# A change to a kernel

A Trainium2 kernel in Tile for eight cores. Each change is traced through the code before it is run; then its result is given, and at the end why.

## The inputs

From the reference program:

~~~python
D_MODEL = 2048
BATCH = 1
SEQ = 256
DEPTH = 1
CHUNK = 64
N_BRANCH = 4
BRANCH_WIDTH = D_MODEL // 2
POOL_WIDTH = BRANCH_WIDTH
POOL_WINDOWS = (2, 4, 8, 16)
POOL_GROUP = POOL_WIDTH // len(POOL_WINDOWS)
SSD_INNER = BRANCH_WIDTH
SSD_HEADDIM = 64
SSD_HEADS = SSD_INNER // SSD_HEADDIM
SSD_STATE = 128
SSD_GROUPS = 4
SSD_HPG = SSD_HEADS // SSD_GROUPS
SSD_CONV = 4
SSD_CONV_DIM = SSD_INNER + 2 * SSD_GROUPS * SSD_STATE
SSD_NORM_GROUPS = SSD_GROUPS
HGRN_KDIM = 128
HGRN_HEADS = BRANCH_WIDTH // HGRN_KDIM
HGRN_VDIM = BRANCH_WIDTH // HGRN_HEADS
HGRN_KEY_WIDTH = HGRN_HEADS * HGRN_KDIM
HGRN_VAL_WIDTH = HGRN_HEADS * HGRN_VDIM
MEM_TOKENS = 256
MEM_HEADS = 4
MEM_WIDTH = BRANCH_WIDTH
MEM_HEAD_DIM = MEM_WIDTH // MEM_HEADS
IN_SPLITS = (POOL_WIDTH, SSD_INNER, SSD_CONV_DIM, SSD_HEADS,
             HGRN_KEY_WIDTH, HGRN_KEY_WIDTH, HGRN_VAL_WIDTH, HGRN_VAL_WIDTH,
             MEM_WIDTH, N_BRANCH * D_MODEL)
IN_COLS = sum(IN_SPLITS)
N_EXPERTS = 64
~~~

The reference program's inputs, by name, type and shape, before any split over the cores:

~~~text
x: bfloat16 [1, 256, 2048]
mem: bfloat16 [1, 256, 2048]
w_in: bfloat16 [1, 2048, 17424]
conv_w: bfloat16 [1, 4, 2048]
conv_b: bfloat16 [1, 2048]
dt_bias: bfloat16 [1, 16]
a_log: bfloat16 [1, 16]
d_skip: bfloat16 [1, 16]
ssd_norm: bfloat16 [1, 1024]
pool_w: bfloat16 [1, 4, 256, 256]
pool_scale: bfloat16 [1, 1024]
hgrn_lb: bfloat16 [1, 1024]
hgrn_norm: bfloat16 [1, 128]
w_mem_kv: bfloat16 [1, 2048, 2048]
w_branch: bfloat16 [1, 4, 1024, 2048]
w_o: bfloat16 [1, 2048, 2048]
ln1_g: bfloat16 [1, 2048]
ln1_b: bfloat16 [1, 2048]
w_router: bfloat16 [1, 2048, 64]
router_bias: bfloat16 [1, 64]
w_exp_gate: bfloat16 [1, 64, 2048, 256]
w_exp_up: bfloat16 [1, 64, 2048, 256]
w_exp_down: bfloat16 [1, 64, 256, 2048]
w_sh_gate: bfloat16 [1, 2048, 256]
w_sh_up: bfloat16 [1, 2048, 256]
w_sh_down: bfloat16 [1, 256, 2048]
ln2_g: bfloat16 [1, 2048]
ln2_b: bfloat16 [1, 2048]
~~~

## The kernel

This version passes the check below. Parts that the changes do not touch are left out, as marked.

~~~python
import numpy as np
import concourse.bass as bass
from concourse import mybir
# ... lines 4 to 9 stand in the diff
AX = mybir.AxisListType
GROUPS = [list(range(8))]
CORES = ("core_a", "core_b", "hbm")
ALPHA = 2.0 ** 0.25
# ... lines 14 to 19 stand in the diff
        "w_branch": (None, None, None, CORES),
        "w_o": (None, CORES, None),
        "w_exp_gate": (None, CORES, None, None),
        "w_exp_up": (None, CORES, None, None),
        "w_exp_down": (None, CORES, None, None),
# ... lines 25 to 31 left out
def _consts(nc):
    c = {}
    eye = np.eye(128, dtype=np.float32)
    c["idb"] = nc.inline_tensor(_bf16(eye), name="c_idb")
    c["idh"] = nc.inline_tensor(eye.astype(np.float16), name="c_idh")
# ... lines 37 to 39 left out
    for m in LEVELS[1:]:
        same = (s // (2 * m)) == (t // (2 * m))
        masks.append(same & ((s // m) % 2 == 0) & ((t // m) % 2 == 1))
    masks.append(((s // 4) == (t // 4)) & (s <= t))
# ... lines 44 to 50 left out
    st = np.zeros((128, 2, 128), np.float32)
    st[:, 0, :] = (s < t)
    st[:, 1, :] = 1.0
    c["strict"] = nc.inline_tensor(_bf16(st), name="c_strict")
    A = np.zeros((4, 128, 2, 256), np.float32)
    for gi, w in enumerate((2, 4, 8, 16)):
# ... lines 57 to 63 left out
    io = np.broadcast_to(np.arange(CAP, dtype=np.float32)[None, :], (128, CAP)).copy()
    c["iota"] = nc.inline_tensor(io, name="c_iota")
    return c
def kernel(tc, ins, outs):
    nc = tc.nc
    C = _consts(nc)
    pid = nc.partition_id()
    V, S, G, T = nc.vector, nc.scalar, nc.gpsimd, nc.tensor
    out = outs[0][0]
    with tc.manual_schedule(engines={mybir.EngineType.PE}), tc.sbuf_pool(name="cst", bufs=1) as cp, tc.sbuf_pool(name="wts", bufs=12) as wp, \
            tc.sbuf_pool(name="act", bufs=1) as ap, \
            tc.psum_pool(name="pb", bufs=6) as pb, tc.psum_pool(name="pbig", bufs=2) as pbig:
        def bank(dt=F32, cols=512):
            return pb.tile([128, cols], dt, name="bank")
# ... lines 78 to 80 left out
        big = []
        def after(a, b, sync=True):
            tc.add_manual_dep(a.ins, b.ins.name,
                              mybir.DependencyInfo(mybir.DependencyClass.Sync if sync else mybir.DependencyClass.NoSync,
                                                   mybir.DependencyReason.DATA), reason="order")
        def bigload(out_, in_):
            ins_ = nc.sync.dma_start(out=out_, in_=in_)
            if len(big) >= INFLIGHT:
# ... lines 89 to 104 stand in the diff
        nc.scalar.dma_start(out=idb[:], in_=C["idb"][:])
        x_sb = wslot()[:, 0:4096].rearrange("p (t d) -> p t d", t=2)
        xr = ins["x"][0].rearrange("(t p) d -> p t d", p=128)
        for h in range(2):
            bigload(x_sb[:, :, h * 1024:(h + 1) * 1024], xr[:, :, h * 1024:(h + 1) * 1024])
# ... lines 110 to 113 left out
        for i in range(4):
            w = wslot()
            wv = w[:].rearrange("p (k c) -> p k c", k=4)
            if i == 0:
                for hk in range(2):
                    bigload(wv[:, 2 * hk:2 * hk + 2], wir[:, 2 * hk:2 * hk + 2, bass.ds(col0, 1040)])
            else:
                bigload(wv, wir[:, i * 4:(i + 1) * 4, bass.ds(col0, 1040)])
            wA.append(wv)
        m_sb = wslot()[:, 0:4096].rearrange("p (t d) -> p t d", t=2)
        bigload(m_sb, ins["mem"][0].rearrange("(t p) d -> p t d", p=128))
        head = pid // 2
        wkr = ins["w_mem_kv"][0].rearrange("(k p) c -> p k c", p=128)
        w_k = load3(wkr[:, :, bass.ds(head * 256, 256)], 16)
        n_wv = len(big)
        w_v = load3(wkr[:, :, bass.ds(head * 256 + 1024, 256)], 16)
        w_q = load3(wir[:, :, bass.ds(head * 256 + 8208, 256)], 16)
        n_g0 = len(big)
        w_g = [load3(wir[:, :, bass.ds(pid * 256 + 9232 + n * 2048, 256)], 16) for n in range(4)]
        wr = cp.tile([128, 16, 64], BF, name="wr")
        bigload(wr[:], ins["w_router"][0].rearrange("(k p) c -> p k c", p=128))
        pws = wslot()
        pwt = pws[:, 0:2048].rearrange("p (g j c) -> p g j c", g=4, j=2)
        bigload(pwt.rearrange("p g j c -> p (g j) c"), ins["pool_w"][0].rearrange("g (j p) c -> p (g j) c", p=128))
# ... lines 138 to 144 stand in the diff
        w_b[0] = load3(wbr[:, 0:16, :], 16)
        w_o = load3(ins["w_o"][0].rearrange("(k p) c -> p k c", p=128), 2)
        def cload(name, shape, dt, src):
            t = cp.tile(shape, dt, name=name)
            G.dma_start(out=t[:], in_=src)
            return t
        prm = cp.tile([96, 128], BF, name="prm")
        V.memset(prm[:], 0.0)
        G.dma_start(out=prm[0:8, :], in_=ins["pool_scale"].rearrange("o (r p) -> (o r) p", p=128))
        G.dma_start(out=prm[8:24, :], in_=ins["ln1_g"].rearrange("o (r p) -> (o r) p", p=128))
        G.dma_start(out=prm[24:40, :], in_=ins["ln1_b"].rearrange("o (r p) -> (o r) p", p=128))
        G.dma_start(out=prm[40:56, :], in_=ins["ln2_g"].rearrange("o (r p) -> (o r) p", p=128))
        G.dma_start(out=prm[56:72, :], in_=ins["ln2_b"].rearrange("o (r p) -> (o r) p", p=128))
        G.dma_start(out=prm[72:80, :], in_=ins["ssd_norm"].rearrange("o (r p) -> (o r) p", p=128))
        cwr = ins["conv_w"][0]
        G.dma_start(out=prm[80:84, :], in_=cwr[:, bass.ds(pid * 128, 128)])
        G.dma_start(out=prm[84:88, :], in_=cwr[:, bass.ds(pid * 128 + 1024, 128)])
        G.dma_start(out=prm[88:89, :], in_=ins["conv_b"][:, bass.ds(pid * 128, 128)])
        G.dma_start(out=prm[89:90, :], in_=ins["conv_b"][:, bass.ds(pid * 128 + 1024, 128)])
        G.dma_start(out=prm[90:91, :], in_=ins["hgrn_norm"][:, :])
        idh = cload("idh", [128, 128], F16, C["idh"][:])
        f32c = cload("f32c", [128, 3, 128], F32, C["f32c"][:])
        U32, ONE32, NEG = f32c[:, 0, :], f32c[:, 1, :], f32c[:, 2, :]
        masks = cload("masks", [128, 6, 128], U8, C["masks"][:])
        strict = cload("strict", [128, 2, 128], BF, C["strict"][:])
        poolA = cload("poolA", [128, 2, 256], F16, C["poolA"][bass.ds(head, 1)].rearrange("o p t c -> p (o t) c"))
        iota = cload("iota", [128, CAP], F32, C["iota"][:])
        hp = cp.tile([128, 3, 2], BF, name="hp")
        G.dma_start(out=hp[:, 0, :], in_=ins["dt_bias"][0, bass.ds(pid * 2, 2)].partition_broadcast(128))
        G.dma_start(out=hp[:, 1, :], in_=ins["a_log"][0, bass.ds(pid * 2, 2)].partition_broadcast(128))
        dsk = cp.tile([128, 1], BF, name="dsk")
        for h in range(2):
            G.dma_start(out=dsk[h * 64:(h + 1) * 64, :],
                        in_=ins["d_skip"][0, bass.ds(pid * 2 + h, 1)].partition_broadcast(64))
        rb = cp.tile([32, 64], BF, name="rb")
        G.dma_start(out=rb[:], in_=ins["router_bias"][0, :].partition_broadcast(32))
        eps = cp.tile([128, 1], F32, name="eps")
        V.memset(eps[:], EPS)
        one = cp.tile([128, 1], F32, name="one")
        V.memset(one[:], 1.0)
        xT = ap.tile([128, 16, 256], BF, name="xT", tag="B0")
        mT = ap.tile([128, 16, 256], BF, name="mT", tag="B1")
        def sigm(dst, src):
            S.activation(dst, src, ACT.Exp, scale=-1.0)
            S.activation(dst, dst, ACT.Ln, bias=one[0:dst.shape[0], 0:1])
            S.activation(dst, dst, ACT.Exp, scale=-1.0)
        def transpose_in(src, dst, nb=4):
            for q in range(4):
                ps = bank(BF, 1024)
                pv = ps[:].rearrange("p (k t) -> p k t", k=4)
                for k in range(4):
                    for t in range(2):
                        T.transpose(pv[:, k, t * 128:(t + 1) * 128], src[:, t, (q * 4 + k) * 128:(q * 4 + k + 1) * 128], idb[:])
                if q % 2 == 0:
                    V.tensor_copy(dst[:, q * 4:q * 4 + 4, :], pv)
                else:
                    S.copy(dst[:, q * 4:q * 4 + 4, :], pv)
        accs = [bank() for _ in range(4)]
        dtpt = pbig.tile([128, 512], F32, name="py")
# ... lines 204 to 207 left out
        a_src = ap.tile([128, 8, 264], F16, name="a_src", tag="AS")
        a_rx = ap.tile([128, 8, 264], F16, name="a_rx", tag="AR")
        for i in range(4):
            if i == 3:
                prp = pbig.tile([128, 1024], BF, name="py")
                T.transpose(prp[:, 0:96], prm[:], idb[0:96, 0:96])
                par = cp.tile([128, 96], F32, name="par")
                V.tensor_copy(par[:], prp[:, 0:96])
                PSC, L1G, L1B, L2G, L2B, SSN = par[:, 0:8], par[:, 8:24], par[:, 24:40], par[:, 40:56], par[:, 56:72], par[:, 72:80]
                CWX, CWB, CBX, CBB, HGN = par[:, 80:84], par[:, 84:88], par[:, 88:89], par[:, 89:90], par[:, 90:91]
                ncb = cp.tile([128, 2], F32, name="ncb")
                V.tensor_scalar(ncb[:], par[:, 88:90], -1.0, None, ALU.mult)
                dg = ap.tile([128, 2, 4, 128], BF, name="dg", tag="h1")
                for j in (4, 5, 6, 7, 0, 1, 2, 3):
                    V.tensor_scalar(dg[:, j // 4, j % 4, :], idb[:], par[:, 80 + j:81 + j], None, ALU.mult)
            for k in range(4):
                kt = i * 4 + k
                last = kt == 15
                for ct in range(8):
                    T.matmul(accs[ct // 2][:, (ct % 2) * 256:(ct % 2) * 256 + 256], wA[i][:, k, ct * 128:(ct + 1) * 128],
                             xT[:, kt, :], start=False, stop=last, skip_group_check=True)
                for t in range(2):
                    T.matmul(dtp[:, t * 16:(t + 1) * 16], xT[:, kt, t * 128:(t + 1) * 128], wA[i][:, k, 1024:1040],
                             start=False, stop=last, skip_group_check=True)
        for b in range(4):
# ... lines 233 to 236 left out
            else:
                S.copy(o, i_)
        a_done = V.tensor_copy(a_src[:, :, 256:264].bitcast(F32).rearrange("p s (t h) -> p s t h", t=2),
                      dtp[:, 0:32].rearrange("p (t s h) -> p s t h", t=2, h=2))
        with tc.collective(replica_groups=GROUPS, shared_outs=[a_rx[:]], sems=1) as cc:
            n = cc.remote_dma_broadcast_einops(a_rx[:].bitcast(F32), a_src[:].bitcast(F32), remote_sem=cc.sems[0], rearrange="R p S f -> S p R f")
            cc.wait_inc(cc.sems[0], n, acquire=[a_rx[:]])
        after(big[n_wv], a_done)
        U_, Z_, XS_, BC_, Q_, F_, I_, GG_ = [a_rx[:, r, 0:256] for r in range(8)]
        dtr = a_rx[:, 3, 256:264].bitcast(F32).rearrange("p (t h) -> p t h", t=2)
        y03 = ap.tile([128, 2, 256], F16, name="y03")
        y12 = ap.tile([128, 2, 256], F16, name="y12")
# ... lines 249 to 255 left out
        V.tensor_copy(xh[:], xT[:, :, bass.ds((V.partition_id() % 2) * 128, 128)])
        kT = ap.tile([128, 2, 256], F16, name="kT", tag="KT")
        vm = ap.tile([128, 2, 256], F16, name="vm", tag="VM")
        qT = ap.tile([128, 2, 128], F16, name="qT", tag="qT")
        ps = bank()
# ... lines 261 to 263 left out
        S.copy(kT[:].rearrange("p c m -> p (c m)"), ps[:])
        cvb = []
        for j, src in ((1, BC_), (0, XS_)):
            ps = bank()
            for sh in range(4):
                T.matmul(ps[:, sh:256], dg[:, j, 3 - sh, :], src[:, 0:256 - sh], start=sh == 0, stop=sh == 3, skip_group_check=True)
            cvb.append(ps)
        cs = ap.tile([128, 2, 256], F32, name="cs", tag="EM")
        bch = ap.tile([128, 256], F16, name="bch", tag="bch")
        xsh = ap.tile([128, 256], F16, name="xsh")
        def conv_silu(j, dst):
# ... lines 275 to 277 left out
            return V.scalar_tensor_tensor(dst, cvb[j][:, 0:256], par[:, 89 - j:90 - j], cs[:, j, :], ALU.add, ALU.mult)
        bc_done = conv_silu(0, bch[:])
        after(big[n_g0 + 1], bc_done)
        bca = ap.tile([128, 8, 256], F16, name="bca", tag="BCA")
        with tc.collective(replica_groups=GROUPS, shared_outs=[bca[:]], sems=1) as cc:
            n = cc.remote_dma_broadcast_einops(bca[:], bch[:], remote_sem=cc.sems[0], repeat="R p f -> S p R f")
            cc.wait_inc(cc.sems[0], n, acquire=[bca[:]])
# ... lines 285 to 290 left out
        V.tensor_tensor_scan(bb[:], one[:, 0:1].broadcast_to([128, 256]), lf[:], 0.0, ALU.mult, ALU.add)
# ... lines 292 to 334 left out
        ps = bank(F16, 1024)
# ... lines 336 to 340 left out
        ps = bank()
# ... lines 342 to 345 left out
        ps = bank()
# ... lines 347 to 351 left out
        T.matmul(psc[:, 2:4], ONE32, ad[:, 0, :], start=True, stop=False)
# ... lines 353 to 360 left out
        pst = bank(F16, 1024)
        for t in range(2):
            T.transpose(pst[:, t * 128:(t + 1) * 128], xsh[:, t * 128:(t + 1) * 128], idh[:])
        pbv = psb[:].rearrange("p (h t c) -> p h t c", h=2, t=2)
        em = ap.tile([128, 2, 3, 128], F32, name="em", tag="EM")
        V.tensor_tensor(em[:, :, 0, :], pbv[:, :, 0, :], NEG.unsqueeze(1).broadcast_to([128, 2, 128]), ALU.add)
        V.tensor_tensor(em[:, :, 2, :], pbv[:, :, 1, :], NEG.unsqueeze(1).broadcast_to([128, 2, 128]), ALU.add)
# ... lines 368 to 371 left out
        xd = ap.tile([128, 2, 128], F16, name="xd")
        for t in range(2):
            for h in range(2):
                V.tensor_scalar(xd[:, t, h * 64:(h + 1) * 64], pst[:, t * 128 + h * 64:t * 128 + (h + 1) * 64],
                                dt_[:, t, h:h + 1], None, ALU.mult)
        ps = bank()
# ... lines 378 to 380 left out
        S.copy(qT[:].rearrange("p c m -> p (c m)"), ps[:, 0:256])
        qk = ap.tile([128, 6, 256], F16, name="qk", tag="QK")
        for j, m in enumerate(LEVELS):
            def hv(a, s):
                return a.rearrange("p (n s m) -> p n s m", s=2, m=m)[:, :, s, :]
            G.tensor_tensor(hv(qk[:, j, :], 1), hv(ee[:, j, :], 1), hv(qf[:], 1), ALU.mult)
# ... lines 387 to 389 left out
        att = ap.tile([128, 3, 128], F16, name="att")
        G.memset(att[:], 0.0)
        gl = ap.tile([128, 8, 256], F16, name="gl", tag="B5")
# ... lines 393 to 402 left out
        ps = bank()
        for c in range(2):
            T.matmul(ps[:, 0:256], qT[:, c, :], kT[:, c, :], start=c == 0, stop=c == 1)
        mx = ap.tile([128, 4], F32, name="mx")
        V.tensor_reduce(mx[:, 0:1], ps[:, 0:256], AX.X, ALU.max)
        V.tensor_scalar(mx[:, 1:2], mx[:, 0:1], -1.0 / 16.0, None, ALU.mult)
        pr = ap.tile([128, 256], F32, name="pr", tag="PRR")
        S.activation(pr[:], ps[:, 0:256], ACT.Exp, bias=mx[:, 1:2], scale=1.0 / 16.0, accum_out=mx[:, 2:3])
        V.reciprocal(mx[:, 3:4], mx[:, 2:3])
        prh = ap.tile([128, 256], F16, name="prh", tag="qT")
# ... lines 413 to 415 left out
        bT = ap.tile([128, 256], F16, name="bT")
        cT = ap.tile([128, 256], F16, name="cT")
        vh = V.partition_id() // 2
        V.tensor_copy(bT[:], bca[:, bass.ds(vh, 1), :].rearrange("p o f -> p (o f)"))
        V.tensor_copy(cT[:], bca[:, bass.ds(vh + 4, 1), :].rearrange("p o f -> p (o f)"))
        psg = bank()
        T.matmul(psg[:, 0:256], bT[:, 0:128], cT[:], start=True, stop=True)
        T.matmul(psg[:, 256:384], bT[:, 128:256], cT[:, 128:256], start=True, stop=True)
        mm = ap.tile([128, 2, 384], F16, name="mm", tag="PWX")
        for h in range(2):
            V.tensor_tensor(mm[:, h, :], em[:, h, :, :].rearrange("p b c -> p (b c)"), psg[:, 0:384], ALU.mult)
        def att_level(j):
# ... lines 428 to 434 left out
            V.copy_predicated(att[:, 0:3:2, :], masks[:, j - 1:j, :].broadcast_to([128, 2, 128]),
                              ph[:, 0:256].rearrange("p (t c) -> p t c", t=2))
        ps = bank(F16, 1024)
        for c in range(2):
            T.transpose(ps[:, c * 128:(c + 1) * 128], prh[:, c * 128:(c + 1) * 128], idh[:])
        pT = ap.tile([128, 2, 128], F16, name="pT")
        S.copy(pT[:].rearrange("p c m -> p (c m)"), ps[:, 0:256])
# ... lines 442 to 445 left out
        ps = bank()
        for c in range(2):
            for k in range(2):
                T.matmul(ps[:, c * 128:(c + 1) * 128], vm[:, k, c * 128:(c + 1) * 128], pT[:, k, :], start=k == 0, stop=k == 1)
        S.copy(y03[:, 1, :], ps[:, 0:256])
        ya = ap.tile([128, 8, 2, 256], F16, name="ya", tag="B2")
        yb = ap.tile([128, 8, 2, 256], F16, name="yb", tag="B3")
        def gather(dst, src):
            with tc.collective(replica_groups=GROUPS, shared_outs=[dst[:]], sems=1) as cc:
                n = cc.remote_dma_broadcast_einops(dst[:].rearrange("p r n t -> p r (n t)"), src[:].rearrange("p n t -> p (n t)"),
                                                   remote_sem=cc.sems[0], repeat="R p f -> S p R f")
                cc.wait_inc(cc.sems[0], n, acquire=[dst[:]])
# ... lines 458 to 460 left out
        for h, py in ((0, psy), (1, psy2)):
            o = py[h * 64:(h + 1) * 64, 0:256]
            T.matmul(o, xd[:, 0, h * 64:(h + 1) * 64], mm[:, h, 0:256], start=True, stop=False)
            T.matmul(o[:, 128:256], xd[:, 1, h * 64:(h + 1) * 64], mm[:, h, 256:384], start=False, stop=True)
# ... lines 465 to 469 left out
        ysd = ap.tile([128, 256], F32, name="ysd", tag="xo")
        for h, py in ((0, psy), (1, psy2)):
            r = slice(h * 64, (h + 1) * 64)
            V.scalar_tensor_tensor(ysd[r, :], xsh[r, :], dskf[r, 0:1], py[r, 0:256], ALU.mult, ALU.add)
# ... lines 474 to 479 left out
        S.activation(osq[:], po[:, 0:256], ACT.Square)
        V.tensor_tensor(y12[:, 0, :], ysd[:], zs[:], ALU.mult)
        og = ap.tile([128, 256], F32, name="og", tag="PRR")
# ... lines 483 to 486 left out
        T.matmul(pm[:, 0:256], ONE32, osq[:], start=True, stop=True)
# ... lines 488 to 491 left out
        gather(yb, y12)
        gate_mm(2, 1, gp2)
        gate_act(2, gp2)
        gp3 = bank()
# ... lines 496 to 502 stand in the diff
            V.tensor_copy(xo[:, :, j, :], xT[:, :, bass.ds(vp * 16 + j * 128, 16)])
        yp = ap.tile([128, 8, 256], F16, name="yp", tag="BCA")
        for o in range(0, 8, 2):
            ps = bank()
# ... lines 507 to 513 left out
        mgh = ap.tile([128, 2, 256], F16, name="mgh", tag="KT")
# ... lines 515 to 523 left out
        def branch(n, step):
            ps = bank()
            for d in range(2):
                for k in range(8):
                    T.matmul(ps[:, d * 256:(d + 1) * 256], w_b[n // 2][:, (n % 2) * 8 + k, d * 128:(d + 1) * 128], yk(n, k),
                             start=k == 0, stop=k == 7)
            pv = ps[:].rearrange("p (d t) -> p d t", d=2)
            if step == 0:
                V.tensor_tensor(mg[:], pv, gl[:, 2 * n:2 * n + 2, :], ALU.mult)
            else:
                tmp = ap.tile([128, 2, 256], F32, name="tmp", tag="E4")
                for d in range(2):
# ... lines 536 to 552 stand in the diff
            for r in range(2 * g, 2 * g + 4):
                if r % 4 == 3:
                    S.activation(yf[:, r, :], yb[:, r, 0, :], ACT.Copy, scale=SSN[:, r:r + 1])
# ... lines 556 to 562 stand in the diff
        def evac_part(ps, d2, engine_v, part):
            for dd in range(2):
                o = part[:, d2 // 4, :, (d2 % 4) * 2 + dd, :].rearrange("p s (j q) -> p j s q", j=2)
                i_ = ps[:, dd * 256:(dd + 1) * 256].rearrange("p (j s q) -> p j s q", j=2, s=8)
                if engine_v:
                    h = V.tensor_copy(o, i_)
                else:
                    h = S.copy(o, i_)
            return h
        for d2 in range(8):
            ps = bank()
            for dd in range(2):
                dt0 = (d2 * 2 + dd) * 128
                for k in range(2):
                    T.matmul(ps[:, dd * 256:(dd + 1) * 256], w_o[:, k, dt0:dt0 + 128], mgh[:, k, :], start=k == 0, stop=k == 1)
            wo_done = evac_part(ps, d2, d2 % 2 == 0, part)
        warm(14)
        with tc.collective(replica_groups=GROUPS, shared_outs=[prx[:]], sems=2) as cc:
            ns = [cc.remote_dma_broadcast_einops(prx[:, q], part[:, q].rearrange("p s d t -> p s (d t)"), remote_sem=cc.sems[q],
# ... lines 582 to 602 stand in the diff
            p3 = pre[:].rearrange("p (d t) -> p d t", d=16)
            mub = mu[:, 0:32].unsqueeze(1)
            rsb = mu[:, 32:64].unsqueeze(1)
            for hf in range(2):
                for eng, a, b in ((V, 0, 6), (G, 6, 8)):
                    r = slice(hf * 8 + a, hf * 8 + b)
                    sh = [128, b - a, 32]
                    pp = p3[:, r, :]
                    eng.tensor_tensor(pp, pp, mub.broadcast_to(sh), ALU.subtract)
                    eng.tensor_tensor(pp, pp, rsb.broadcast_to(sh), ALU.mult)
                    eng.tensor_tensor(pp, pp, gg[:, r].unsqueeze(2).broadcast_to(sh), ALU.mult)
# ... lines 614 to 631 stand in the diff
        hw = ap.tile([32, 2048], BF, name="hw", tag="HW")
        ww = ap.tile([32, 64], F32, name="ww")
        rps = bank()
        warm(8)
        hw_done = []
        def ln1_half(q):
            r = slice(q * 8, q * 8 + 8)
            S.copy(hh[:, r, :], h1[:, r, :])
            ps = bank(BF, 1024)
            for k in range(8):
                T.transpose(ps[0:32, k * 128:(k + 1) * 128], hh[:, q * 8 + k, :], idb[:])
            for k in range(8):
                T.matmul(rps[0:32, 0:64], hh[:, q * 8 + k, :], wr[:, q * 8 + k, :], start=(q == 0 and k == 0), stop=False)
            S.copy(hw[:, q * 1024:q * 1024 + 512], ps[0:32, 0:512])
            hw_done.append(V.tensor_copy(hw[:, q * 1024 + 512:q * 1024 + 1024], ps[0:32, 512:1024]))
# ... lines 647 to 653 stand in the diff
                                               sizes={"j": 2})
            cc.wait_inc(cc.sems[0], n, acquire=[H[:]])
        sc = ap.tile([32, 64], F32, name="sc")
        sigm(sc[:], rps[0:32, 0:64])
        ch = ap.tile([32, 64], F32, name="ch")
        V.tensor_tensor(ch[:], sc[:], rb[:], ALU.add)
# ... lines 660 to 663 left out
        V.tensor_tensor(gsc[:], g8[:, :, 0], g8[:, :, 1], ALU.add)
# ... lines 665 to 670 left out
        V.copy_predicated(cm[:], gm[:].unsqueeze(2).broadcast_to([32, 8, 8]), ch[:].rearrange("p (g e) -> p g e", g=8))
        etop = ap.tile([32, 8], F32, name="etop")
        V.max(etop[:], cm[:].rearrange("p g e -> p (g e)"))
        wt = ap.tile([32, 64], F32, name="wt")
        wsum = ap.tile([32, 2], F32, name="wsum")
        V.scalar_tensor_tensor(wt[:], cm[:].rearrange("p g e -> p (g e)"), etop[:, 7:8], sc[:], ALU.is_ge, ALU.mult)
# ... lines 677 to 683 stand in the diff
            cc.wait_inc(cc.sems[0], n, acquire=[W[:]])
        def glu(ps, nw, dst):
            sgt = ap.tile([128, 2 * nw], F32, name="glus%d" % nw, tag="E4")
            sigm(sgt[:], ps[:, 0:2 * nw])
            V.tensor_tensor(sgt[:], sgt[:], ps[:, 0:2 * nw], ALU.mult)
            V.tensor_tensor(dst, sgt[:], ps[:, 2 * nw:4 * nw], ALU.mult)
        hT = ap.tile([128, 16, 256], BF, name="hT", tag="B2")
        for q in range(4):
            ps = bank(BF, 1024)
            pv = ps[:].rearrange("p (k t) -> p k t", k=4)
            for k in range(4):
                for j in range(2):
                    T.transpose(pv[:, k, j * 128:(j + 1) * 128], H[:, j, q * 4 + k:2048:16], idb[:])
            if q % 2 == 0:
                S.copy(hT[:, q * 4:q * 4 + 4, :], pv)
            else:
                V.tensor_copy(hT[:, q * 4:q * 4 + 4, :], pv)
        warm(6)
        wm = ap.tile([128, 2, 8], F32, name="wm")
        V.tensor_copy(wm[:], W[:, :, bass.ds(vp * 8, 8)])
        sel = ap.tile([128, 2, 8], BF, name="sel")
        V.tensor_scalar(sel[:], wm[:], 0.0, None, ALU.is_gt)
        ps = bank()
        T.matmul(ps[:, 0:8], strict[:, 0, :], sel[:, 0, :], start=True, stop=True)
        T.matmul(ps[:, 8:16], strict[:, 1, :], sel[:, 0, :], start=True, stop=False)
        T.matmul(ps[:, 8:16], strict[:, 0, :], sel[:, 1, :], start=False, stop=True)
        pos = ap.tile([128, 16], F32, name="pos")
        V.tensor_scalar(pos[:], sel[:].rearrange("p j e -> p (j e)"), 1.0, -1e4, ALU.subtract, ALU.mult)
        V.tensor_tensor(pos[:], pos[:], ps[:, 0:16], ALU.add)
        Gt = ap.tile([128, 2, 8, CAP], BF, name="Gt", tag="EM")
        Gw = ap.tile([128, 2, 8, CAP], BF, name="Gw", tag="QK")
        posv = pos[:].rearrange("p (j e) -> p j e", j=2)
        for q in range(4):
# ... lines 717 to 722 stand in the diff
        n_e = len(big)
        for q in range(4):
            for i in range(2):
                e = 2 * q + i
                wes[e] = (load3(weg[e].rearrange("(k p) c -> p k c", p=128), 16, "B1" if e == 4 else None),
# ... lines 728 to 734 stand in the diff
            for half in range(4):
                ps = bank()
                for k in range(4):
                    kt = half * 4 + k
                    for j in range(2):
                        T.matmul(ps[:, k * 128:(k + 1) * 128], H[:, j, kt * 128:(kt + 1) * 128],
# ... lines 741 to 744 left out
                else:
                    S.copy(o, ps[:])
            xgs[q] = xg
        def gate_up(e):
            ps = bank()
            for wi in range(2):
                for f in range(2):
                    o = ps[:, (wi * 2 + f) * CAP:(wi * 2 + f + 1) * CAP]
                    for k in range(16):
                        T.matmul(o, wes[e][wi][:, k, f * 128:(f + 1) * 128], xgs[e // 2][:, k, (e % 2) * CAP:(e % 2 + 1) * CAP],
                                 start=k == 0, stop=k == 15)
            a = ap.tile([128, 2, CAP], BF, name="aex%d" % (e % 3))
            glu(ps, CAP, a[:].rearrange("p f t -> p (f t)"))
            acts[e] = a
        def down(q):
            for c in range(4):
                py = pbig.tile([128, 512], F32, name="py")
                for f in range(2):
                    for i in range(2):
                        T.matmul(py[i * CAP:(i + 1) * CAP, :], acts[2 * q + i][:, f, :],
                                 wes[2 * q + i][2][:, f, c * 512:(c + 1) * 512], start=f == 0, stop=f == 1)
                o = ysb2[q // 2][:, q % 2, c * 512:(c + 1) * 512]
                if c % 2 == 0:
                    V.tensor_copy(o, py[:])
                else:
                    S.copy(o, py[:])
# ... lines 771 to 774 left out
        gate_up(2)
        down(0)
        gather_tok(2)
        gate_up(3)
# ... lines 779 to 796 stand in the diff
        gate_up(5)
        down(2)
        GwT = ap.tile([128, 4, 256], BF, name="GwT", tag="PWX")
        ps = bank(BF, 1024)
        for q in range(4):
            for j in range(2):
                T.transpose(ps[:, q * 256 + j * 128:q * 256 + (j + 1) * 128],
                            Gw[:, j, 2 * q:2 * q + 2, :].rearrange("p e c -> p (e c)"), idb[:])
        S.copy(GwT[:].rearrange("p q t -> p (q t)"), ps[:])
        def combine(qs, dst, with_shared):
            for d2 in range(8):
                ps = bank()
                for dd in range(2):
                    dt0 = (d2 * 2 + dd) * 128
                    o = ps[:, dd * 256:(dd + 1) * 256]
                    for n_, q in enumerate(qs):
                        T.matmul(o, ysb2[q // 2][:, q % 2, dt0:dt0 + 128], GwT[:, q, :], start=n_ == 0,
                                 stop=n_ == len(qs) - 1 and not with_shared)
# ... lines 815 to 822 stand in the diff
            ns = [cc.remote_dma_broadcast_einops(prxe[:, q], early[:, q].rearrange("p s d t -> p s (d t)"), remote_sem=cc.sems[q],
                                                 rearrange="R p S f -> S p R f") for q in range(2)]
            for q in range(2):
                cc.wait_inc(cc.sems[q], ns[q], acquire=[prxe[:, q]])
# ... lines 827 to 846 stand in the diff
            ps = bank(BF, 1024)
            for k in range(8):
# ... lines 849 to 855 stand in the diff
            for q in range(2):
                cc.wait_inc(cc.sems[q], ns[q], acquire=[fin[:, q]])
        for q in range(2):
            nc.sync.dma_start(out=ov[:, q], in_=fin[:, q])
~~~

## The check

Each version is built for the chip and then run in the instruction-level simulator with its race detector on. The run must end, and the outputs must be finite and agree with the reference within bounds. A version can fail by a data race, a semaphore race, a deadlock, NaN or inf, wrong values, a read of memory that it has not written, or a refusal by the build. The simulator fills memory that was never written with NaN and refuses most reads of bytes that still belong to an earlier tile. Tile gives a tile its slot at its first write; tiles of one tag take their slots in the order in which the code first writes them, while other ready work may be reordered; a deadlock over slots is found when the kernel is built.

## Change 1, to the kernel above

~~~diff
--- before.py
+++ after.py
@@ -4,6 +4,7 @@
 F32 = mybir.dt.float32
 F16 = mybir.dt.float16
 BF = mybir.dt.bfloat16
+I32 = mybir.dt.int32
 U8 = mybir.dt.uint8
 ACT = mybir.ActivationFunctionType
 ALU = mybir.AluOpType
@@ -14,6 +15,7 @@
 EPS = 1e-5
 LEVELS = (128, 64, 32, 16, 8, 4)
 CAP = 64
+BASE = 64
 INFLIGHT = 2
 def input_shard_spec():
     return {
@@ -89,16 +91,19 @@
                 after(ins_, big[-INFLIGHT])
             big.append(ins_)
             return ins_
-        def load3(src, a, tag=None):
+        def load3(src, a, tag=None, chain=True):
             w = wslot() if tag is None else ap.tile([128, 4096], BF, name="wx", tag=tag)
             v = w[:, 0:4096].rearrange("p (a c) -> p a c", a=a)
-            bigload(v, src)
+            if chain:
+                bigload(v, src)
+            else:
+                nc.sync.dma_start(out=v, in_=src)
             return v
         zb = cp.tile([128, 128], BF, name="zb")
         V.memset(zb[:], 0.0)
         ZR = zb[:].unsqueeze(1).broadcast_to([128, 4, 128])
         def warm(n):
-            jk = pbig.tile([128, 512], F32, name="py")
+            jk = bank()
             for i in range(n):
                 T.matmul(jk[:], zb[:], ZR, start=True, stop=True)
         idb = cp.tile([128, 128], BF, name="idb")
@@ -138,7 +143,7 @@
         wshg = pws[:, 2048:3072].rearrange("p (w k c) -> p w k c", w=2, k=16)
         bigload(wshg[:, 0], ins["w_sh_gate"][0].rearrange("(p k) c -> p k c", p=128))
         bigload(wshg[:, 1], ins["w_sh_up"][0].rearrange("(p k) c -> p k c", p=128))
-        wsh = cp.tile([128, 2, 16, 32], BF, name="wsh")
+        wsh = cp.tile([128, 16, 2, 32], BF, name="wsh")
         wbr = ins["w_branch"][0].rearrange("n (k p) c -> p (n k) c", p=128)
         n_wb = len(big)
         w_b = [None, load3(wbr[:, 16:32, :], 16)]
@@ -496,7 +501,7 @@
         for d in range(2):
             gate_mm(3, d, gp3)
         gate_act(3, gp3)
-        G.tensor_copy(wsh[:], wshg)
+        G.tensor_copy(wsh[:].rearrange("p k w c -> p w k c"), wshg)
         xo = ap.tile([128, 16, 2, 16], BF, name="xo", tag="xo")
         vp = V.partition_id()
         for j in range(2):
@@ -536,17 +541,22 @@
                     V.tensor_tensor(tmp[:, d], pv[:, d], gl[:, 2 * n + d, :], ALU.mult)
                     V.tensor_tensor((mgh if step == 3 else mg)[:, d], mg[:, d], tmp[:, d], ALU.add)
         branch(3, 0)
+        branch(0, 1)
         yf = ap.tile([128, 8, 256], F16, name="yf", tag="SG")
         fac = ap.tile([128, 4, 256], F32, name="fac", tag="AS")
         sq32 = ap.tile([128, 8, 256], BF, name="sq32", tag="AR")
         S.activation(sq32[:, 0:4], yb[:, 0:4, 0, :], ACT.Square)
         V.tensor_tensor(sq32[:, 4:8], yb[:, 4:8, 0, :], yb[:, 4:8, 0, :], ALU.mult)
-        branch(2, 1)
+        nps = []
         for g in range(0, 4, 2):
             ps = bank()
             for gg in range(2):
                 for j in range(2):
                     T.matmul(ps[:, gg * 256:(gg + 1) * 256], strict[:, 1, :], sq32[:, 2 * (g + gg) + j, :], start=j == 0, stop=j == 1)
+            nps.append(ps)
+        branch(2, 2)
+        for g in (0, 2):
+            ps = nps[g // 2]
             fv = fac[:, g:g + 2, :].rearrange("p g t -> p (g t)")
             S.activation(fv, ps[:], ACT.Ln, scale=1.0 / 256.0, bias=eps[:, 0:1])
             S.activation(fv, fv, ACT.Exp, scale=-0.5)
@@ -556,7 +566,6 @@
                     G.tensor_tensor(yf[:, r, :], yf[:, r, :], fac[:, r // 2, :], ALU.mult)
                 else:
                     V.scalar_tensor_tensor(yf[:, r, :], yb[:, r, 0, :], SSN[:, r:r + 1], fac[:, r // 2, :], ALU.mult, ALU.mult)
-        branch(0, 2)
         branch(1, 3)
         part = ap.tile([128, 2, 8, 8, 32], F16, name="part", tag="B1")
         prx = ap.tile([128, 2, 8, 256], F16, name="prx", tag="B2")
@@ -582,21 +591,24 @@
                                                  rearrange="R p S f -> S p R f") for q in range(2)]
             for q in range(2):
                 cc.wait_inc(cc.sems[q], ns[q], acquire=[prx[:, q]])
-        def layer_norm(pre, dst, gg, bb_, half_done=None):
-            pvt = pre[:].rearrange("p (d t) -> p t d", d=16)
-            sq = ap.tile([128, 512], F32, name="lnsq", tag="E4")
-            st = ap.tile([128, 64], F32, name="lnst")
-            S.activation(sq[:], pre[:], ACT.Square)
-            V.tensor_reduce(st[:, 0:32], pvt, AX.X, ALU.add)
-            V.tensor_reduce(st[:, 32:64], sq[:].rearrange("p (d t) -> p t d", d=16), AX.X, ALU.add)
-            warm(5)
+        def layer_norm(sums, resid, pre, dst, gg, bb_, half_done=None):
+            sq = ap.tile([128, 2, 256], F32, name="lnsq", tag="E4")
+            st = ap.tile([128, 2, 64], F32, name="lnst")
+            for q in range(2):
+                pq = pre[:, q * 256:(q + 1) * 256]
+                V.scalar_tensor_tensor(pq, resid[:, q * 256:(q + 1) * 256], ALPHA, sums[q][:, 0:256], ALU.mult, ALU.add)
+                S.activation(sq[:, q], pq, ACT.Square)
+                V.tensor_reduce(st[:, q, 0:32], pq.rearrange("p (d t) -> p t d", d=8), AX.X, ALU.add)
+                V.tensor_reduce(st[:, q, 32:64], sq[:, q].rearrange("p (d t) -> p t d", d=8), AX.X, ALU.add)
+            warm(4)
             pl = bank()
-            T.matmul(pl[:, 0:64], ONE32, st[:], start=True, stop=True)
+            for q in range(2):
+                T.matmul(pl[:, 0:64], ONE32, st[:, q, :], start=q == 0, stop=q == 1)
             mu = ap.tile([128, 64], F32, name="lnmu")
-            V.tensor_scalar(mu[:], pl[:, 0:64], 1.0 / 2048.0, None, ALU.mult)
+            V.tensor_scalar(mu[:, 0:32], pl[:, 0:32], 1.0 / 2048.0, None, ALU.mult)
             m2 = ap.tile([128, 32], F32, name="lnm2")
-            V.tensor_tensor(m2[:], mu[:, 0:32], mu[:, 0:32], ALU.mult)
-            V.tensor_tensor(mu[:, 32:64], mu[:, 32:64], m2[:], ALU.subtract)
+            V.scalar_tensor_tensor(m2[:], mu[:, 0:32], -1.0, mu[:, 0:32], ALU.mult, ALU.mult)
+            V.scalar_tensor_tensor(mu[:, 32:64], pl[:, 32:64], 1.0 / 2048.0, m2[:], ALU.mult, ALU.add)
             V.tensor_scalar(mu[:, 32:64], mu[:, 32:64], 0.0, None, ALU.max)
             S.activation(mu[:, 32:64], mu[:, 32:64], ACT.Ln, bias=eps[:, 0:1])
             S.activation(mu[:, 32:64], mu[:, 32:64], ACT.Exp, scale=-0.5)
@@ -614,18 +626,13 @@
                     eng.tensor_tensor(dst[:, r, :], pp, bb_[:, r].unsqueeze(2).broadcast_to(sh), ALU.add)
                 if half_done is not None:
                     half_done(hf)
-        def sum_parts(rxs):
-            ps = bank()
+        def sum_parts(rx, ps, first, last):
             for q in range(2):
-                n = 0
-                for rx in rxs:
-                    for r in range(8):
-                        T.matmul(ps[:, q * 256:(q + 1) * 256], idh[:], rx[:, q, r, :], start=n == 0, stop=n == 8 * len(rxs) - 1)
-                        n += 1
-            return ps
-        ps = sum_parts([prx])
+                for r in range(8):
+                    T.matmul(ps[q][:, 0:256], idh[:], rx[:, q, r, :], start=first and r == 0, stop=last and r == 7)
+        ps1 = [bank(), bank()]
+        sum_parts(prx, ps1, True, True)
         pre = ap.tile([128, 512], F32, name="pre", tag="ADB")
-        V.scalar_tensor_tensor(pre[:], xo[:].rearrange("p d j q -> p (d j q)"), ALPHA, ps[:], ALU.mult, ALU.add)
         h1 = ap.tile([128, 16, 32], F32, name="h1", tag="h1")
         hh = ap.tile([128, 16, 32], BF, name="hh", tag="kf")
         hl = ap.tile([128, 16, 32], BF, name="hl", tag="qf")
@@ -647,7 +654,7 @@
             V.tensor_tensor(hl[:, r, :], h1[:, r, :], hh[:, r, :], ALU.subtract)
             for k in range(8):
                 T.matmul(rps[0:32, 0:64], hl[:, q * 8 + k, :], wr[:, q * 8 + k, :], start=False, stop=(q == 1 and k == 7))
-        layer_norm(pre, h1[:], L1G, L1B, ln1_half)
+        layer_norm(ps1, xo[:].rearrange("p d j q -> p (d j q)"), pre, h1[:], L1G, L1B, ln1_half)
         H = ap.tile([128, 2, 2048], BF, name="H", tag="B0")
         with tc.collective(replica_groups=GROUPS, shared_outs=[H[:]], sems=1) as cc:
             n = cc.remote_dma_broadcast_einops(H[:], hw[:], remote_sem=cc.sems[0], repeat="R (j p) c -> S (R p) j c",
@@ -677,7 +684,7 @@
         V.tensor_reduce(wsum[:, 0:1], wt[:], AX.X, ALU.add)
         V.reciprocal(wsum[:, 1:2], wsum[:, 0:1])
         ww_done = V.tensor_scalar(ww[:], wt[:], wsum[:, 1:2], 2.5, ALU.mult, ALU.mult)
-        W = ap.tile([128, 2, 64], F32, name="W")
+        W = ap.tile([128, 2, 64], F32, name="W", tag="bch")
         with tc.collective(replica_groups=GROUPS, shared_outs=[W[:]], sems=1) as cc:
             n = cc.remote_dma_broadcast_einops(W[:], ww[:], remote_sem=cc.sems[0], repeat="R (j p) c -> S (R p) j c",
                                                sizes={"j": 2})
@@ -717,6 +724,18 @@
             V.tensor_tensor(Gt[:, :, 2 * q:2 * q + 2, :], iota[:].unsqueeze(1).unsqueeze(1).broadcast_to([128, 2, 2, CAP]),
                             posv[:, :, 2 * q:2 * q + 2].unsqueeze(3).broadcast_to([128, 2, 2, CAP]), ALU.is_equal)
         G.tensor_tensor(Gw[:], Gt[:], wm[:].unsqueeze(3).broadcast_to([128, 2, 8, CAP]), ALU.mult)
+        s64 = ap.tile([128, 2, 64], BF, name="s64", tag="qT")
+        G.tensor_scalar(s64[:], W[:], 0.0, None, ALU.is_gt)
+        pcn = bank()
+        for j in range(2):
+            T.matmul(pcn[:, 0:64], strict[:, 1, :], s64[:, j, :], start=j == 0, stop=j == 1)
+        for j in range(2):
+            T.matmul(pcn[:, 64:72], strict[:, 1, :], sel[:, j, :], start=j == 0, stop=j == 1)
+        cnt = ap.tile([128, 1], F32, name="cnt")
+        cnti = ap.tile([128, 9], I32, name="cnti")
+        V.tensor_reduce(cnt[:], pcn[:, 0:64], AX.X, ALU.max)
+        V.tensor_copy(cnti[:, 8:9], cnt[:])
+        V.tensor_copy(cnti[:, 0:8], pcn[:, 64:72])
         ysb2 = [ap.tile([128, 2, 2048], BF, name="ysb%d" % i, tag="B%d" % (3 + i)) for i in range(2)]
         weg, weu, wed = ins["w_exp_gate"][0], ins["w_exp_up"][0], ins["w_exp_down"][0]
         xgs, wes, acts = {}, {}, {}
@@ -728,7 +747,7 @@
                           load3(weu[e].rearrange("(k p) c -> p k c", p=128), 16, "B4" if e == 4 else None),
                           load3(wed[e].rearrange("(k p) c -> p k c", p=128), 2))
         after(big[n_wb + 1], y12_done)
-        after(big[n_e + 6], wo_done)
+        after(big[n_e + 5], wo_done)
         after(big[n_e + 9], ww_done)
         def gather_tok(q):
             xg = ap.tile([128, 16, 128], BF, name="xg%d" % (q % 2), tag=("AS", "AR")[q % 2])
@@ -779,18 +798,19 @@
         wsd = ap.tile([128, 512], BF, name="wsd", tag="gs")
         for j in range(4):
             G.dma_start(out=wsd[32 * j:32 * j + 32, :], in_=ins["w_sh_down"][0][:, j * 512:(j + 1) * 512])
-        psh, psu = bank(), bank()
-        for w, ps in enumerate((psh, psu)):
-            for k in range(16):
-                T.matmul(ps[0:32, 0:256], wsh[:, w, k, :], hT[:, k, :], start=k == 0, stop=k == 15)
+        psh = bank()
+        for k in range(16):
+            T.matmul(psh[0:64, 0:256], wsh[:, k], hT[:, k, :], start=k == 0, stop=k == 15)
         sgs = ap.tile([32, 256], F32, name="sgs", tag="zs")
+        sup = ap.tile([32, 256], F32, name="sup", tag="PRR")
         sigm(sgs[:], psh[0:32, 0:256])
         V.tensor_tensor(sgs[:], sgs[:], psh[0:32, 0:256], ALU.mult)
+        V.tensor_copy(sup[:], psh[32:64, 0:256])
         ash = ap.tile([128, 4, 256], BF, name="ash", tag="ADB")
         G.memset(ash[:], 0.0)
         for j in range(4):
             r = slice(32 * j, 32 * j + 32)
-            V.tensor_tensor(ash[r, j, :], sgs[:], psu[0:32, 0:256], ALU.mult)
+            V.tensor_tensor(ash[r, j, :], sgs[:], sup[:], ALU.mult)
         gate_up(4)
         down(1)
         gather_tok(3)
@@ -815,8 +835,8 @@
                     if with_shared:
                         T.matmul(o, wsd[:, dt0 % 512:dt0 % 512 + 128], ash[:, dt0 // 512, :], start=False, stop=True)
                 evac_part(ps, d2, d2 % 2 == 0, dst)
-        early = ap.tile([128, 2, 8, 8, 32], F16, name="early", tag="B0")
-        prxe = ap.tile([128, 2, 8, 256], F16, name="prxe", tag="B1")
+        early = ap.tile([128, 2, 8, 8, 32], F16, name="early", tag="B1")
+        prxe = ap.tile([128, 2, 8, 256], F16, name="prxe", tag="B3")
         prx2 = ap.tile([128, 2, 8, 256], F16, name="prx2", tag="B2")
         combine((0, 1, 2), early, True)
         with tc.collective(replica_groups=GROUPS, shared_outs=[prxe[:]], sems=2) as cc:
@@ -827,20 +847,87 @@
         gate_up(6)
         gate_up(7)
         down(3)
-        part2 = ap.tile([128, 2, 8, 8, 32], F16, name="part2", tag="B0")
+        part2 = ap.tile([128, 2, 8, 8, 32], F16, name="part2", tag="B1")
         combine((3,), part2, False)
-        warm(14)
+        ps2 = [pbig.tile([128, 512], F32, name="py") for _ in range(2)]
+        sum_parts(prxe, ps2, True, False)
+        warm(4)
         with tc.collective(replica_groups=GROUPS, shared_outs=[prx2[:]], sems=2) as cc:
             ns = [cc.remote_dma_broadcast_einops(prx2[:, q], part2[:, q].rearrange("p s d t -> p s (d t)"), remote_sem=cc.sems[q],
                                                  rearrange="R p S f -> S p R f") for q in range(2)]
             for q in range(2):
                 cc.wait_inc(cc.sems[q], ns[q], acquire=[prx2[:, q]])
-        ps = sum_parts([prxe, prx2])
+        rv = nc.values_load(cnti[0:1, 8:9], min_val=0, max_val=256,
+                            skip_runtime_bounds_check_because="a count of at most 256 tokens")
+        with tc.If(rv > BASE):
+            ovf = ap.tile([128, 2, 8, 8, 32], F16, name="ovf", tag="B1")
+            V.memset(ovf[:], 0.0)
+            with tc.For_i(0, 8, 1) as e:
+                ne = nc.values_load(cnti[0:1, bass.ds(e, 1)], min_val=0, max_val=256,
+                                    skip_runtime_bounds_check_because="a count of at most 256 tokens")
+                with tc.If(ne > BASE):
+                    wgo = load3(weg[bass.ds(e, 1)].rearrange("o (k p) c -> p (o k) c", p=128), 16, chain=False)
+                    wuo = load3(weu[bass.ds(e, 1)].rearrange("o (k p) c -> p (o k) c", p=128), 16, chain=False)
+                    wdo = load3(wed[bass.ds(e, 1)].rearrange("o (k p) c -> p (o k) c", p=128), 2, chain=False)
+                    for c in range((256 - BASE + CAP - 1) // CAP):
+                        with tc.If(ne > BASE + c * CAP):
+                            po_ = ap.tile([128, 2, 2], F32, name="po_")
+                            V.tensor_scalar(po_[:, :, 0:1], posv[:, :, bass.ds(e, 1)], float(BASE + c * CAP), None, ALU.subtract)
+                            V.tensor_copy(po_[:, :, 1:2], wm[:, :, bass.ds(e, 1)])
+                            gto = ap.tile([128, 2, CAP], BF, name="gto", tag="bT")
+                            gwo = ap.tile([128, 2, CAP], BF, name="gwo", tag="cT")
+                            V.tensor_tensor(gto[:], iota[:].unsqueeze(1).broadcast_to([128, 2, CAP]),
+                                            po_[:, :, 0:1].broadcast_to([128, 2, CAP]), ALU.is_equal)
+                            V.tensor_tensor(gwo[:], gto[:], po_[:, :, 1:2].broadcast_to([128, 2, CAP]), ALU.mult)
+                            xgo = ap.tile([128, 16, CAP], BF, name="xgo", tag="AS")
+                            for h in range(2):
+                                ps = bank()
+                                for k in range(8):
+                                    for j in range(2):
+                                        T.matmul(ps[:, k * CAP:(k + 1) * CAP], H[:, j, (h * 8 + k) * 128:(h * 8 + k + 1) * 128], gto[:, j, :],
+                                                 start=j == 0, stop=j == 1)
+                                V.tensor_copy(xgo[:, h * 8:h * 8 + 8, :].rearrange("p k c -> p (k c)"), ps[:])
+                            ps = bank()
+                            for wi, w in enumerate((wgo, wuo)):
+                                for f in range(2):
+                                    for k in range(16):
+                                        T.matmul(ps[:, (wi * 2 + f) * CAP:(wi * 2 + f + 1) * CAP], w[:, k, f * 128:(f + 1) * 128], xgo[:, k, :],
+                                                 start=k == 0, stop=k == 15)
+                            aco = ap.tile([128, 2, CAP], BF, name="aco", tag="pT")
+                            glu(ps, CAP, aco[:].rearrange("p f t -> p (f t)"))
+                            yo = ap.tile([CAP, 2048], BF, name="yo", tag="SG")
+                            for q in range(4):
+                                ps = bank()
+                                for f in range(2):
+                                    T.matmul(ps[0:CAP, :], aco[:, f, :], wdo[:, f, q * 512:(q + 1) * 512], start=f == 0, stop=f == 1)
+                                S.copy(yo[:, q * 512:(q + 1) * 512], ps[0:CAP, :])
+                            ps = bank(BF, 1024)
+                            for j in range(2):
+                                T.transpose(ps[0:CAP, j * 128:(j + 1) * 128], gwo[:, j, :], idb[:])
+                            gwt = ap.tile([CAP, 256], BF, name="gwt", tag="xd")
+                            V.tensor_copy(gwt[:], ps[0:CAP, 0:256])
+                            for dt0 in range(16):
+                                ps = bank()
+                                T.matmul(ps[:, 0:256], yo[:, dt0 * 128:(dt0 + 1) * 128], gwt[:], start=True, stop=True)
+                                o = ovf[:, dt0 // 8, :, dt0 % 8, :].rearrange("p s (j q) -> p j s q", j=2)
+                                V.tensor_tensor(o, o, ps[:, 0:256].rearrange("p (j s q) -> p j s q", j=2, s=8), ALU.add)
+            prxo = ap.tile([128, 2, 8, 256], F16, name="prxo", tag="B4")
+            with tc.collective(replica_groups=GROUPS, shared_outs=[prxo[:]], sems=2) as cc:
+                ns = [cc.remote_dma_broadcast_einops(prxo[:, q], ovf[:, q].rearrange("p s d t -> p s (d t)"), remote_sem=cc.sems[q],
+                                                     rearrange="R p S f -> S p R f") for q in range(2)]
+                for q in range(2):
+                    cc.wait_inc(cc.sems[q], ns[q], acquire=[prxo[:, q]])
+            for q in range(2):
+                ps = bank()
+                for r in range(8):
+                    T.matmul(ps[:, 0:256], idh[:], prxo[:, q, r, :], start=r == 0, stop=r == 7)
+                hq = h1[:, q * 8:q * 8 + 8, :].rearrange("p d t -> p (d t)")
+                V.scalar_tensor_tensor(hq, ps[:, 0:256], 1.0 / ALPHA, hq, ALU.mult, ALU.add)
+        sum_parts(prx2, ps2, False, True)
         pre2 = ap.tile([128, 512], F32, name="pre2", tag="EM")
-        V.scalar_tensor_tensor(pre2[:], h1[:].rearrange("p d t -> p (d t)"), ALPHA, ps[:], ALU.mult, ALU.add)
         ob = ap.tile([128, 16, 32], BF, name="ob", tag="VM")
         fo = ap.tile([32, 2, 1024], BF, name="fo", tag="HW")
-        fin = ap.tile([128, 2, 2, 1024], BF, name="fin", tag="B3")
+        fin = ap.tile([128, 2, 2, 1024], BF, name="fin", tag="B0")
         ov = out.rearrange("(j q) (h c) -> q h j c", j=2, h=2)
         warm(8)
         def ln2_half(q):
@@ -849,7 +936,7 @@
                 T.transpose(ps[0:32, k * 128:(k + 1) * 128], ob[:, q * 8 + k, :], idb[:])
             S.copy(fo[:, q, 0:512], ps[0:32, 0:512])
             V.tensor_copy(fo[:, q, 512:1024], ps[0:32, 512:1024])
-        layer_norm(pre2, ob[:], L2G, L2B, ln2_half)
+        layer_norm(ps2, h1[:].rearrange("p d t -> p (d t)"), pre2, ob[:], L2G, L2B, ln2_half)
         with tc.collective(replica_groups=GROUPS, shared_outs=[fin[:]], sems=2) as cc:
             ns = [cc.remote_dma_broadcast_einops(fin[:, q], fo[:, q], remote_sem=cc.sems[q], repeat="R (j p) c -> S (R p) j c",
                                                  sizes={"j": 2}) for q in range(2)]
~~~

### Trace

1. Hunks in order.
 - `I32` and `BASE = 64` are added.
 - `load3` gains `chain`; with False it skips `big`.
 - `warm` takes its junk tile from `bank()` (pool pb, 6 slots), not pbig (2).
 - `wsh` becomes [128,16,2,32], and the GpSimd copy is permuted to match.
 - Branch order becomes 3,0,2,1; the norm sums go into two held banks, `nps`.
 - `layer_norm` takes two PSUM sums and does the residual itself, per half.
 - `sum_parts` fills given banks with first/last flags.
 - `W` gets tag bch. `s64` (qT), `pcn`, `cnt` and `cnti` are new.
 - A load dependency moves from n_e+6 to n_e+5.
 - Gate and up of the shared expert share one 64-row matmul; `sup` has tag PRR.
 - `early` and `part2` go to B1, `prxe` to B3, `fin` to B0. An overflow `If` is added, with `ovf` (B1) and `prxo` (B4).

2. `jk = bank()`: can six pb slots run out while PE runs in code order? At `warm(4)` in the first norm the two banks of `ps1` are live, and jk makes three. jk has only its matmuls as accessors, so it is released after them. Then `pl`, `rps` and a transpose bank follow: five at most, since `ps1` is read out before `pl`'s result is used. In the early phase `accs` hold four, leaving two. Warm calls in left-out lines cannot be counted. The printed places fit.

3. The pbig change has a purpose: `ps2` holds both pbig slots from `sum_parts(prxe, ps2, True, False)` to the second norm. Does anything between take "py"? `down(3)` is before it. The `If` body uses only `bank()`, and the later `warm(8)` and `warm(4)` use pb too. No slot cycle here.

4. Accumulation over that span: for q=0, r=0 sets start on `ps2[0][:, 0:256]`, r=1..7 add; q=1 uses another bank. `prx2` then adds with start False, and r=7 stops. The Trainium skill's PSUM page says a start clears the bits of the whole 2 KiB bank; each open group has its own bank and no other matmul names those banks, so the partial sums survive. In `pcn`, columns 0:64 finish before the start on 64:72, and bits are cleared, not data.

5. Branches. `branch(0, 1)` now comes before 2. It needs `w_b[0]`, gated by `after(big[n_wb + 1], y12_done)`; `y12_done` feeds `gather(yb, y12)`, earlier in code. Slots: x, four wA, m, k, v, q, four w_g, pws, w_b[1], w_b[0] make it number 16 of 12 slots, so it needs number 4, a wA long finished. Step 0 still writes `mg`, step 3 still writes `mgh`, and branch 1 remains after the `yf` loop. `nps` holds two banks over one branch bank. `yk` is left out, but `yf` holds the normalised `yb[:, r, 0, :]`, which is y12's first part, branch 1; branch 2 can read the other part. No value is read early on the printed lines.

6. `layer_norm`. Halves q are columns q*256 to q*256+255, eight d of 32 tokens, matching `part[:, d2 // 4]`. `scalar_tensor_tensor` has one PSUM tensor input, `sums[q]`, as VectorE requires. The statistics over d=8 are added by two matmuls into `pl[:, 0:64]`. m2 is −mu², and `pl/2048 + m2` is the variance. `mu` columns 0:32 and 32:64 are both written before use. `pre` is fully written over two trips.

7. Shared expert. `wsh[:, k]` is 2×32 contiguous columns: 64 output rows, gate 0–31 and up 32–63. 16 trips cover k. `sup` copies rows 32–63 to partitions 0–31; then `ash[r, j]` reads two SBUF inputs both starting at partition 0, so the start-quadrant hazard of the Trainium skill's VectorE page does not arise. `sup` is 1024 bytes, as `pr` was.

8. Tags. B1: `part`, then expert 4's gate weight, then `early`, `part2`, `ovf`. `early` is first written in `combine((0, 1, 2))`, after `gate_up(4)`. B3: `ysb2[0]` holds q 0 and 1, last read by that combine; `combine((3,))` reads `ysb2[1]`. So `prxe` can take B3 there, and `shared_outs` places it under the collective. B0: H stays until the overflow matmuls, and `fin` is later. B4: `prxo` follows `ysb2[1]`, whose last read is `combine((3,))`. Each is 8192 bytes. Was H endangered by the old tag? Not its data: formerly `early` took B0 after H's last read; now that the overflow matmuls read H, it would have had to wait there for a slot freed only behind it, and the move cures it.

9. `W` in bch: 2*64*4 = 512 bytes, as bch's 256*2. bch is read by its collective, whose results are consumed far earlier. `s64` is 256 bytes in qT's 512; `prh` was read into `pT` earlier. GpSimd reads only SBUF in `G.tensor_scalar(s64...)`. `lnst` grows 256 bytes while the separate `W` slot goes away; cnt, cnti and po_ are tens of bytes.

10. Counts. `strict[:, 1, :]` is ones, so all partitions of `pcn[:, 0:64]` hold 64 expert counts. `cnti[:, 8:9]` and `[:, 0:8]` are both written before `values_load`. Can cores disagree on the `If` and hang in its collective? `rv` is the maximum over all 64 columns of `W`, broadcast to every core, so they agree. `ne` differs per core, but its inner block holds no collective.

11. Overflow body. c runs 0,1,2: offsets 64, 128, 192, covering positions 64–255. Unselected tokens carry +1e4 and match no iota. xgo fills 8*64 = 512 columns per bank. Weights: `"o (k p) c -> p (o k) c"` with o=1 gives 16, 16 and 2 rows of 4096 columns in all. `ovf` is zeroed first; if no local expert overflows, zeros are sent. h1 gets sum/ALPHA, then is multiplied by ALPHA. xgo 2048 bytes in AS (4224), yo 4096 in SG (4096), gwt 512 in xd: all fit. The loads with `chain=False` avoid a manual edge into a loop; their consumers are tile accesses. No `big` index after this shifts.

12. `after(big[n_e + 5], wo_done)`: this is expert 1's down weight, number 23 of the slots, needing number 11. `wo_done` needs only `w_o`, loaded before n_e. No cycle; the gate merely starts one load earlier.

13. Weighing: no printed line yields a race, a cycle or an unwritten read. The riskiest new access is `prxe` landing in B3 where `ysb2[0]` lay, closed by `combine((3,), part2, False)` reading only `ysb2[1]`. The remaining doubt is builder treatment of a collective and loop inside `If` with PE scheduled by hand, which no printed line decides. The forecast is a pass.

Verdict before the run: it passes the check (chance of passing: 73 in 100).

### Result

The version passed the check.

## Why change 1 passed

A near version deadlocked:

~~~text
concourse.bass_interp.DeadlockException: Deadlock detected!
Tile bank_2599 (needed by I-2561, BassTileConditionalBlock from kernel.py::862) is waiting for a slot of tag 'bank' (without tag= or offset=, a tile's tag is its name) of pool 'pb' (bufs=6); only 2 of that tag's slots are held (by bank_2525, bank_2526), but this control-flow block can't start until as many are free as its body uses.
If the tiles on a line above must be live at the same time, raise bufs= for their tag or give some of them another tag.
Core 0, ins I-3178, InstMatmult from kernel.py::632 deadlocked waiting for instruction I-2561, BassTileConditionalBlock from kernel.py::862 to start in instruction I-3178
[cut]
~~~

From that version to this one:

~~~diff
--- before.py
+++ after.py
@@ -104,5 +104,5 @@
         ZR = zb[:].unsqueeze(1).broadcast_to([128, 4, 128])
         def warm(n):
-            jk = pbig.tile([128, 512], F32, name="py")
+            jk = bank()
             for i in range(n):
                 T.matmul(jk[:], zb[:], ZR, start=True, stop=True)
@@ -850,5 +850,5 @@
         part2 = ap.tile([128, 2, 8, 8, 32], F16, name="part2", tag="B1")
         combine((3,), part2, False)
-        ps2 = [bank(), bank()]
+        ps2 = [pbig.tile([128, 512], F32, name="py") for _ in range(2)]
         sum_parts(prxe, ps2, True, False)
         warm(4)
~~~

The weak place is the PSUM slots across `with tc.If(rv > BASE):`. The message states the builder rule: a control-flow block "can't start until as many are free as its body uses". The body calls `bank()` 24 times per pass of `c` (2 + 1 + 4 + 1 + 16) and twice more for `prxo`. The message has it waiting with only two of `pb`'s six slots held, so four free slots are not enough for it; the exact demand is not printed.

In the near version, `ps2 = [bank(), bank()]` took two of the six. `bank_2525` and `bank_2526`, likely those tiles, are the only slots held when I-2561, the conditional block, waits. They are freed only after `sum_parts(prx2, ps2, False, True)` and the norm, both behind the block. I-3178 is an `InstMatmult` from line 632, which by the hunk headers is the matmul in `sum_parts`, as line 862 is the `If`; only the `prx2` call lies behind the block. It waits for I-2561 to start: a cycle.

Here `ps2 = [pbig.tile([128, 512], F32, name="py") for _ in range(2)]` holds the sums in `pbig`, whose tag the body never uses, so `pb` can drain to empty. `jk = bank()` belongs to the same fix: both `pbig` slots stay held through the `warm(4)` right after `sum_parts(prxe, ps2, True, False)`, so a junk tile there would wait for a slot freed only after it (not run). The kernel before the change had no block between.

On a chip. No chip run of this version is shown, and a pass in the simulator leaves that open.

The trace in hindsight. The forecast was right. Step 3 decided it: both `pbig` slots stay held, and the body and the warm calls take only `bank()`. It tested only whether `py` was taken again, never what the block itself demands of `pb`, and step 13 names `prxe` in B3 as the riskiest access instead of this.

Step 12 is false in "`wo_done` needs only `w_o`": those matmuls also read `mgh`, hence the branches and both `w_b` loads. These too precede `n_e`, so its conclusion stands.

The result settles step 13's doubt: the builder accepts the loop and collective inside the `If`. Whether the test takes that arm is not shown. Steps 2 and 5 met left-out lines; step 5 inferred `yk` from `yf`.

To carry over. When a PSUM sum is kept open across a new conditional block, count the slots the body needs in each pool tag against those still held when it must start, and where too few are free, check that the holder's release does not come after the block.
